# A change to a kernel

A Trainium2 kernel in Tile. Each change is traced through the code before it is run; then its result is given, and at the end why.

## The inputs

From the reference program:

~~~python
D_MODEL = 1024
BATCH = 1
SEQ = 1024
DEPTH = 1
CHUNK = 64
N_MEM = 256
GDN_HEAD_DIM = 128
GDN_WIDTH = D_MODEL
GDN_HEADS = GDN_WIDTH // GDN_HEAD_DIM
CONV_WIDTH = 4
GLA_HEADS = 4
GLA_KEY_WIDTH = D_MODEL // 2
GLA_VAL_WIDTH = D_MODEL
GLA_KEY_DIM = GLA_KEY_WIDTH // GLA_HEADS
GLA_VAL_DIM = GLA_VAL_WIDTH // GLA_HEADS
GLA_GATE_RANK = 16
GLA_GATE_TAU = 16.0
XATTN_HEADS = 4
XATTN_HEAD_DIM = D_MODEL // XATTN_HEADS
D_FF = 4 * D_MODEL
NORM_EPS = 1e-6
IN_SIZES = (GDN_WIDTH, GDN_WIDTH, GDN_WIDTH, GDN_WIDTH, GDN_HEADS, GDN_HEADS,
            GLA_KEY_WIDTH, GLA_KEY_WIDTH, GLA_VAL_WIDTH, GLA_VAL_WIDTH, GLA_GATE_RANK,
            D_MODEL, D_MODEL)
IN_WIDTH = 4 * GDN_WIDTH + 2 * GDN_HEADS + 2 * GLA_KEY_WIDTH + 2 * GLA_VAL_WIDTH + GLA_GATE_RANK + 2 * D_MODEL
kernel_name = "hybrid_gdn_gla_gated_merge_xattn_sqrelu"
_drawn_inputs = setup_inputs
def setup_inputs(seed: int = 0) -> dict:
    key = jax.random.key(seed)
    ks = iter(jax.random.split(key, 32))
    nrm = lambda shape, scale: jax.random.normal(next(ks), shape, jnp.float32) * scale
    gain = lambda n: 1.0 + nrm((DEPTH, n), 0.02)
    a_log = jnp.log(jax.random.uniform(next(ks), (DEPTH, GDN_HEADS), jnp.float32, 1.0, 16.0))
    dt = jnp.exp(jax.random.uniform(next(ks), (DEPTH, GDN_HEADS), jnp.float32, np.log(1e-3), np.log(1e-1)))
    dt_bias = dt + jnp.log(-jnp.expm1(-dt))
    return {
        "x": nrm((BATCH, SEQ, D_MODEL), 1.0),
        "mem": nrm((BATCH, N_MEM, D_MODEL), 1.0),
        "norm_mix_g": gain(D_MODEL),
        "w_in": nrm((DEPTH, D_MODEL, IN_WIDTH), D_MODEL ** -0.5),
        "gdn_conv_w": nrm((DEPTH, CONV_WIDTH, 3 * GDN_WIDTH), CONV_WIDTH ** -0.5),
        "gdn_a_log": a_log,
        "gdn_dt_bias": dt_bias,
        "gdn_norm_g": gain(GDN_HEAD_DIM),
        "gla_w_gate2": nrm((DEPTH, GLA_GATE_RANK, GLA_KEY_WIDTH), GLA_GATE_RANK ** -0.5),
        "gla_b_gate": nrm((DEPTH, GLA_KEY_WIDTH), 0.1),
        "gla_norm_g": gain(GLA_VAL_DIM),
        "w_branch_gdn": nrm((DEPTH, GDN_WIDTH, D_MODEL), GDN_WIDTH ** -0.5),
        "w_branch_gla": nrm((DEPTH, GLA_VAL_WIDTH, D_MODEL), GLA_VAL_WIDTH ** -0.5),
        "w_out": nrm((DEPTH, D_MODEL, D_MODEL), D_MODEL ** -0.5),
        "norm_xattn_g": gain(D_MODEL),
        "norm_mem_g": gain(D_MODEL),
        "xattn_wq": nrm((DEPTH, D_MODEL, D_MODEL), D_MODEL ** -0.5),
        "xattn_wk": nrm((DEPTH, D_MODEL, D_MODEL), D_MODEL ** -0.5),
        "xattn_wv": nrm((DEPTH, D_MODEL, D_MODEL), D_MODEL ** -0.5),
        "xattn_wo": nrm((DEPTH, D_MODEL, D_MODEL), D_MODEL ** -0.5),
        "norm_mlp_g": gain(D_MODEL),
        "mlp_w1": nrm((DEPTH, D_MODEL, D_FF), D_MODEL ** -0.5),
        "mlp_w2": nrm((DEPTH, D_FF, D_MODEL), D_FF ** -0.5),
        "norm_final_g": 1.0 + nrm((D_MODEL,), 0.02),
    }
def setup_inputs(seed=0):
    import zlib
    import numpy as np
    out = dict(_drawn_inputs(seed))
    spreads = {}
    factors = {'norm_mix_g': 3.325,
     'gdn_norm_g': 8.0,
     'gla_b_gate': 3.995,
     'gla_norm_g': 8.0,
     'norm_xattn_g': 8.0,
     'norm_mem_g': 8.0,
     'norm_mlp_g': 14.066,
     'norm_final_g': 8.426}
    for name, (base, spread) in spreads.items():
        noise = np.random.default_rng([zlib.crc32(name.encode()), seed]).standard_normal(out[name].shape)
        drawn = base * np.exp(spread * noise) if base else spread * noise
        out[name] = __import__('jax').numpy.asarray(drawn.astype(out[name].dtype))
    for name, factor in factors.items():
        out[name] = (out[name] * factor).astype(out[name].dtype)
    return out
~~~

## The kernel

This version passes the check below. Parts that the changes do not touch are left out, as marked.

~~~python
from collections import deque
from contextlib import ExitStack
import numpy as np
import concourse.bass as bass
import concourse.tile as tile
from concourse import mybir
from concourse.masks import make_identity
F32 = mybir.dt.float32
F32R = mybir.dt.float32r
AF = mybir.ActivationFunctionType
ALU = mybir.AluOpType
AX = mybir.AxisListType
MUL, ADD, SUB = ALU.mult, ALU.add, ALU.subtract
P = 128
D = 1024
T = 1024
NB = 8
MEM = 256
GH = 8
LH = 4
XH = 4
EPS = 1e-6
HALF = 512
NEG = -1.0e30
URGENT = 4000
NFILL = 5
EARLY = 2
def c3(t):
    return t.rearrange("p (c t) -> p c t", t=P)
def bcol(t, n):
    return t.rearrange("p (c t) -> p c t", t=1).broadcast_to([P, t.shape[1], n])
class Layer:
    def __init__(self, ctx, tc, a):
        self.ctx, self.tc, self.nc, self.a = ctx, tc, tc.nc, a
        self.n = 0
        self.dense = deque()
    def name(self, s):
        self.n += 1
        return f"{s}_{self.n}"
    def pool(self, ctx, name, side, bufs=1):
        return ctx.enter_context(self.tc.tile_pool(name=name, bufs=bufs, side=side, reuse_waits="tile"))
    def til(self, pool, shape, tag, dt=F32, bufs=None):
        kw = {} if bufs is None else {"bufs": bufs}
        return pool.tile(list(shape), dt, tag=tag, name=self.name(tag), **kw)
    def psd(self):
        return self.ps.tile([P, HALF], F32, tag="d", name=self.name("pd"), bufs=4)
    def pss(self):
        return self.ps.tile([P, HALF], F32, tag="s", name=self.name("ps"), bufs=4)
    def urgent(self):
        return self.tc.high_priority(offset=URGENT)
    def push(self, name, gen):
        self.dense.append((name, gen))
    def fill(self, n):
        while n > 0 and self.dense:
            try:
                next(self.dense[0][1])
                n -= 1
            except StopIteration:
                self.dense.popleft()
    def until(self, name):
        while any(k == name for k, _ in self.dense):
            self.fill(1)
    def drain(self):
        while self.dense:
            self.fill(1)
    def mm3(self, out, pairs):
        nc = self.nc
        n = len(pairs)
        for i, ((lh, ll), (rh, rl)) in enumerate(pairs):
            nc.tensor.matmul(out, lh, rh, start=(i == 0), stop=False)
            yield
            nc.tensor.matmul(out, lh, rl, start=False, stop=False)
            yield
            nc.tensor.matmul(out, ll, rh, start=False, stop=(i == n - 1))
            yield
    def all3(self, out, pairs):
        for _ in self.mm3(out, pairs):
            pass
    def pairs_fm(self, w, c0, act, half, m=P, ks=range(NB)):
        hi, lo = act[half]
        return [((w[0][:, k, c0:c0 + m], w[1][:, k, c0:c0 + m]), (hi[:, k, :], lo[:, k, :])) for k in ks]
    def pairs_tm(self, act, tb, w, ks=range(NB)):
        hi, lo = act[tb // 4]
        ts = slice((tb % 4) * P, (tb % 4 + 1) * P)
        return [((hi[:, k, ts], lo[:, k, ts]), (w[0][:, k, :], w[1][:, k, :])) for k in ks]
    def g_fm(self, getw, cols, act, evict, m=P, halves_first=False):
        w = getw()
        n = len(cols)
        for i in range(2 * n):
            j, half = (i % n, i // n) if halves_first else (i // 2, i % 2)
            pt = self.psd()
            yield from self.mm3(pt[:m], self.pairs_fm(w, cols[j], act, half, m))
            with self.urgent():
                evict(j, half, pt)
    def rsqrt(self, pool, v, n):
        nc = self.nc
        y = self.til(pool, [P, 8], "rs_y", bufs=2)[:, :n]
        t = self.til(pool, [P, 8], "rs_t", bufs=2)[:, :n]
        o = self.til(pool, [P, 8], "rs_o", bufs=3)[:, :n]
        nc.gpsimd.tensor_tensor(y, v, self.mhalf[:, :n], ALU.pow)
        nc.vector.tensor_tensor(t, y, y, MUL)
        nc.vector.tensor_tensor(t, t, v, MUL)
        nc.vector.tensor_scalar(t, t, -0.5, 1.5, MUL, ADD)
        nc.vector.tensor_tensor(o, y, t, MUL)
        return o
    def split(self, raw, hi, lo, lo_eng=None):
        nc = self.nc
        nc.scalar.activation(hi, raw, AF.Copy)
        (lo_eng or nc.gpsimd).tensor_tensor(lo, raw, hi.bitcast(F32), SUB)
    def wunit(self, wp, src, shape, lo_eng=None, bufs=2, raws=3):
        nc = self.nc
        with self.urgent():
            hi = self.til(wp, [P] + shape, "whi", F32R, bufs=bufs)
            lo = self.til(wp, [P] + shape, "wlo", F32R, bufs=bufs)
            st = shape[0] // 2
            for i in range(2):
                s = (slice(None), slice(i * st, (i + 1) * st))
                raw = self.til(wp, [P, st] + shape[1:], "raw", bufs=raws)
                nc.sync.dma_start(raw, src[s])
                self.split(raw, hi[s], lo[s], lo_eng)
        return hi, lo
    def transpose4(self, srcs):
        pt = self.pss()
        for i, s in enumerate(srcs):
            self.nc.tensor.transpose(pt[:, i * P:(i + 1) * P], s, self.ident)
        return pt
    def slot(self, name, shape=(2, NB, HALF), dt=F32R):
        pool = self.bp if name[0] == "A" else self.bp2
        return self.til(pool, (P,) + shape, name, dt, bufs=1)
    def act(self, name):
        t = self.slot(name)
        return t[:, 0], t[:, 1]
    def colsum(self, out, src, n):
        for i in range(n):
            self.nc.tensor.matmul(out[:, i:i + 1], src[:, i * P:(i + 1) * P], self.ones, start=True, stop=True)
    def rms_cols(self, pool, acc, n, scale=1.0 / D):
        pt = self.pss()
        self.colsum(pt, acc, n)
        v = self.til(pool, [P, 16], "n_v", bufs=2)[:, :n]
        self.nc.vector.tensor_scalar(v, pt[:, :n], scale, EPS, MUL, ADD)
        return self.rsqrt(pool, v, n)
    def rows_of(self, r, n):
        pt = self.pss()
        for i in range(n):
            self.nc.tensor.matmul(pt[:, i * P:(i + 1) * P], r[:, i:i + 1].broadcast_to([P, P]), self.ident,
                                  start=True, stop=True)
        return pt
    def sumsq_add(self, pool, acc, blk, src, eng, tag, bufs):
        nc = self.nc
        if blk == 0:
            nc.scalar.activation(acc, src, AF.Square)
            return
        q = self.til(pool, [P, HALF], tag, bufs=bufs)[:, :src.shape[1]]
        nc.scalar.activation(q, src, AF.Square)
        eng.tensor_tensor(acc, acc, q, ADD)
    def scaled_split(self, pool, src, g, rb, hi, lo, lo_eng, tag, bufs):
        q = self.til(pool, [P, HALF], tag, bufs=bufs)
        self.nc.vector.scalar_tensor_tensor(q, src, g, rb, MUL, MUL)
        self.split(q, hi, lo, lo_eng)
    def consts(self):
        nc, a = self.nc, self.a
        cp = self.cp = self.pool(self.ctx, "const", "left")
        self.ident = self.til(cp, [P, P], "ident")
        make_identity(self.tc.nc, self.ident)
        self.mhalf = self.til(cp, [P, 16], "mhalf")
        nc.vector.memset(self.mhalf, -0.5)
        self.ones = self.til(cp, [P, 1], "ones")
        nc.vector.memset(self.ones, 1.0)
        cols = self.til(cp, [P, 56], "cols")
        with self.urgent():
            nc.sync.dma_start(cols, a["cols"])
        self.g_mix, self.g_x = cols[:, 0:8], cols[:, 8:16]
        self.g_mem, self.g_mlp = cols[:, 16:24], cols[:, 24:32]
        self.b_gate, self.g_fin = cols[:, 32:36], cols[:, 48:56]
        self.a_log, self.dt_bias = cols[:, 39:40], cols[:, 40:41]
        gh = self.til(cp, [P, 3], "ghalf")
        nc.vector.tensor_scalar(gh, cols[:, 36:39], 0.5, None, MUL)
        self.g_gdn, self.g_gla = gh[:, 0:1], gh[:, 1:3]
        self.convw = self.til(cp, [P, 24, 4], "convw")
        nc.sync.dma_start(self.convw, a["convw"])
        self.tm = self.til(cp, [P, NB, 2, GH], "tm")
        self.geg = self.til(cp, [P, NB, GH], "geg")
        self.gneg = self.til(cp, [P, NB, GH], "gneg")
    def phase0(self, wp):
        nc, a = self.nc, self.a
        with ExitStack() as ctx:
            sp = self.pool(ctx, "p0", "right")
            mraw = self.til(sp, [P, NB, MEM], "mraw", bufs=1)
            mT = self.til(sp, [P, 2, NB, MEM], "mT", F32R, bufs=1)
            with self.urgent():
                for i in range(2):
                    nc.sync.dma_start(mraw[:, 4 * i:4 * i + 4], a["memT"][:, 4 * i:4 * i + 4])
                for k in range(NB):
                    g = self.g_mem[:, k:k + 1]
                    nc.scalar.activation(mT[:, 0, k], mraw[:, k], AF.Copy, scale=g)
                    nc.vector.scalar_tensor_tensor(mT[:, 1, k], mraw[:, k], g, mT[:, 0, k].bitcast(F32), MUL, SUB)
            xs = []
            def load_x(half):
                x = self.til(sp, [P, NB, HALF], "x", bufs=2)
                with self.urgent():
                    for k in range(0, NB, 2):
                        nc.sync.dma_start(x[:, k:k + 2], a["xT"][:, k:k + 2, half * HALF:(half + 1) * HALF])
                xs.append(x)
            def sums(src, w):
                acc = self.til(sp, [P, HALF], "acc", bufs=3)[:, :w]
                with self.urgent():
                    for k in range(NB):
                        self.sumsq_add(sp, acc, k, src[:, k], nc.vector, "sq", 2)
                return acc
            kv, rm = {}, []
            def project(which, u):
                if u == 0:
                    kv[which] = self.til(sp, [P, 2, NB, MEM], "kv", F32R, bufs=1)
                dst = kv[which]
                w = self.wunit(wp, a[which][u], [NB, 256], nc.vector)
                for j in range(2):
                    pt = self.psd()
                    js = slice(j * P, (j + 1) * P)
                    yield from self.mm3(pt[:, :MEM], [((w[0][:, k, js], w[1][:, k, js]),
                                                       (mT[:, 0, k], mT[:, 1, k])) for k in range(NB)])
                    o = u * 2 + j
                    with self.urgent():
                        nc.scalar.activation(dst[:, 0, o, :], pt[:, :MEM], AF.Copy)
                        nc.vector.tensor_tensor(dst[:, 1, o, :], pt[:, :MEM], dst[:, 0, o, :].bitcast(F32), SUB)
            def fold_q(h):
                kT = kv["wk"]
                w = self.wunit(wp, a["wqT"][h], [2, 1024], nc.vector)
                for fb in range(0, NB, 2):
                    pt = self.psd()
                    for j in range(2):
                        fs = slice((fb + j) * P, (fb + j + 1) * P)
                        yield from self.mm3(pt[:, j * MEM:(j + 1) * MEM],
                                            [((w[0][:, k, fs], w[1][:, k, fs]),
                                              (kT[:, 0, 2 * h + k, :], kT[:, 1, 2 * h + k, :])) for k in range(2)])
                    with self.urgent():
                        st = self.til(sp, [P, 2, MEM], "gst", bufs=3)
                        for j in range(2):
                            nc.vector.tensor_tensor(st[:, j, :], pt[:, j * MEM:(j + 1) * MEM], rm[1], MUL)
                        nc.sync.dma_start(self.Gd[h][:, fb:fb + 2, :], st)
            def fold_o(h):
                vT = kv["wv"]
                w = self.wunit(wp, a["wo"][h], [2, 1024])
                for mb in range(2):
                    ms = slice(mb * P, (mb + 1) * P)
                    for half in range(2):
                        pt = self.psd()
                        s = slice(half * HALF, (half + 1) * HALF)
                        yield from self.mm3(pt, [((vT[:, 0, 2 * h + k, ms], vT[:, 1, 2 * h + k, ms]),
                                                  (w[0][:, k, s], w[1][:, k, s])) for k in range(2)])
                        with self.urgent():
                            st = self.til(sp, [P, 2, MEM], "gst", bufs=3)
                            nc.scalar.activation(st.rearrange("p a b -> p (a b)"), pt, AF.Copy, scale=rm[0][:, mb:mb + 1])
                            for j in range(2):
                                nc.sync.dma_start(self.Ud[half * 2 + j][:, 2 * h + mb, :], st[:, j, :])
            def x_norm(half, acc):
                r = self.rms_cols(sp, acc, 4)
                self.fill(16)
                rb = self.rows_of(r, 4)
                hi, lo = self.hT[half]
                for k in range(NB):
                    with self.urgent():
                        self.scaled_split(sp, xs[half][:, k], self.g_mix[:, k:k + 1], rb, hi[:, k], lo[:, k],
                                          nc.gpsimd if k % 2 else nc.vector, "sx", 4)
            for u in range(4):
                self.push(f"K{u}", project("wk", u))
                if u == 1:
                    self.push_gate(wp, sp, 0, 2, "gst", 3, 3)
            for h in range(XH):
                self.push(f"Q{h}", fold_q(h))
            for u in range(4):
                self.push(f"V{u}", project("wv", u))
                self.push(f"O{u}", fold_o(u))
                if u == 1:
                    self.push_gate(wp, sp, 2, 2, "gst", 3, 3)
            self.fill(1)
            load_x(0)
            acc = [sums(xs[0], HALF)]
            self.until("K0")
            self.fill(1)
            load_x(1)
            self.fill(11)
            x_norm(0, acc[0])
            acc.append(sums(xs[1], HALF))
            macc = sums(mraw, MEM)
            self.until("K1")
            self.fill(8)
            x_norm(1, acc[1])
            self.until("g0")
            rm.append(self.rms_cols(sp, macc, 2))
            self.until("K2")
            pt = self.rows_of(rm[0], 2)
            rm.append(self.til(sp, [P, MEM], "rmb", bufs=1))
            nc.scalar.activation(rm[1], pt[:, :MEM], AF.Copy)
            self.drain()
    def log1p(self, e, w):
        nc = self.nc
        nc.scalar.activation(w, e, AF.Copy, bias=1.0)
        nc.vector.scalar_tensor_tensor(e, w, 1.0, e, SUB, SUB)
        nc.scalar.activation(w, w, AF.Ln)
        nc.vector.tensor_tensor(w, w, e, SUB)
    def g_small(self, wp, sp):
        nc = self.nc
        sm = self.sm = self.til(sp, [96, T], "sm", bufs=1)
        def evict(j, half, pt):
            nc.scalar.activation(sm[:, half * HALF:(half + 1) * HALF], pt[:96], AF.Copy)
        return self.g_fm(lambda: self.wunit(wp, self.a["w_small"], [NB, 96]), [0], self.hT, evict, m=96)
    def decay_rows(self, sp):
        nc, sm = self.nc, self.sm
        y = self.til(sp, [P, T], "g1")[:8]
        e = self.til(sp, [P, T], "g1")[:8]
        l = self.til(sp, [P, T], "g1")[:8]
        nc.scalar.activation(y, sm[0:8], AF.Identity, bias=self.dt_bias[:8])
        nc.scalar.activation(e, y, AF.Abs)
        nc.scalar.activation(e, e, AF.Exp, scale=-1.0)
        self.log1p(e, l)
        nc.vector.scalar_tensor_tensor(l, y, 0.0, l, ALU.max, ADD)
        na = self.til(sp, [P, 1], "na", bufs=1)[:8]
        nc.scalar.activation(na, self.a_log[:8], AF.Exp)
        nc.vector.tensor_scalar(l, l, na, -1.0, MUL, MUL)
        gb = self.til(sp, [P, T], "g1")[:64]
        nc.gpsimd.memset(gb, 0.0)
        nc.vector.tensor_tensor_scan(gb[0:8], self.mask[:8], l, 0.0, MUL, ADD)
        nc.sync.dma_start(self.gcd, gb[0:8])
        nc.scalar.activation(gb[32:40], sm[32:40], AF.Tanh, scale=0.5)
        nc.vector.tensor_scalar(gb[32:40], gb[32:40], 0.5, 0.5, MUL, ADD)
        return gb
    def decay_cols(self, gb):
        nc = self.nc
        pt = self.pss()
        for c in range(NB):
            nc.tensor.transpose(pt[:, c * 64:(c + 1) * 64], gb[:, c * P:(c + 1) * P], self.ident[:64, :64])
        nc.vector.tensor_copy(self.tm, pt.rearrange("p (a b c) -> p a b c", b=2, c=32)[:, :, :, 0:GH])
        nc.scalar.activation(self.geg, self.tm[:, :, 0], AF.Exp)
        nc.vector.tensor_scalar(self.gneg, self.geg, -1.0, None, MUL)
    def push_gla_qk(self, wp, sp, h):
        nc = self.nc
        qk = [self.til(sp, [P, T], "qk", bufs=3) for _ in range(2)]
        def evict(j, half, pt):
            nc.scalar.activation(qk[j][:, half * HALF:(half + 1) * HALF], pt, AF.Copy,
                                 scale=(float(P) ** -0.5, 1.0)[j])
        self.push(f"qk{h}", self.g_fm(lambda: self.wunit(wp, self.a["w_gla"][3 * h], [NB, 256]),
                                      [0, P], self.hT, evict))
        return qk
    def push_gla_v(self, wp, sp, h):
        nc = self.nc
        v = self.til(sp, [P, NB, 256], "v", bufs=1)
        def gen():
            w = self.wunit(wp, self.a["w_gla"][3 * h + 1], [NB, 256])
            for g in range(4):
                pt = self.psd()
                for j in range(2):
                    yield from self.mm3(pt[:, j * 256:(j + 1) * 256], self.pairs_tm(self.hT, g * 2 + j, w))
                with self.urgent():
                    nc.scalar.activation(v[:, g * 2:g * 2 + 2, :], pt.rearrange("p (a b) -> p a b", a=2), AF.Copy)
        self.push(f"v{h}", gen())
        return v
    def push_gla_r(self, wp, sp, h):
        nc = self.nc
        sr = self.til(sp, [P, 2, T], "sr", bufs=1)
        def evict(j, half, pt):
            s = slice(half * HALF, (half + 1) * HALF)
            th = self.til(sp, [P, HALF], "th", bufs=1)
            nc.scalar.activation(th, pt, AF.Tanh, scale=0.5)
            nc.vector.scalar_tensor_tensor(sr[:, j, s], th, 1.0, pt, ADD, MUL)
        self.push(f"r{h}", self.g_fm(lambda: self.wunit(wp, self.a["w_gla"][3 * h + 2], [NB, 256]),
                                     [0, P], self.hT, evict))
        return sr
    def gla_gate(self, sp, h):
        nc = self.nc
        zb = self.til(sp, [P, T], "g1")
        for half in range(2):
            s = slice(half * HALF, (half + 1) * HALF)
            pt = self.pss()
            nc.tensor.matmul(pt, self.w2g[:, h * P:(h + 1) * P], self.sm[:, s], start=True, stop=True)
            nc.scalar.activation(zb[:, s], pt, AF.Identity, bias=self.b_gate[:, h:h + 1])
        e = self.til(sp, [P, T], "g1")
        l = self.til(sp, [P, T], "g1")
        nc.scalar.activation(e, zb, AF.Abs)
        nc.scalar.activation(e, e, AF.Exp, scale=-1.0)
        self.log1p(e, l)
        nc.vector.scalar_tensor_tensor(l, zb, 0.0, l, ALU.min, SUB)
        bc = self.til(sp, [P, T], "bc", bufs=1)
        nc.vector.tensor_tensor_scan(bc, self.mask, l, 0.0, MUL, ADD)
        return bc
    def gla_prep(self, sp, qk, bc):
        nc = self.nc
        sc = 1.0 / 16.0
        qT, kT = qk
        c64 = lambda t: t.rearrange("p (c t) -> p c t", t=64)
        ext = lambda: self.til(sp, [P, T], "ex", bufs=4)
        qd, kd, xc = ext(), ext(), ext()
        nc.vector.tensor_tensor(c64(qd), c64(bc), c64(bc)[:, :, 32:33].broadcast_to([P, 16, 64]), SUB)
        nc.scalar.activation(kd, qd, AF.Exp, scale=-sc)
        nc.scalar.activation(qd, qd, AF.Exp, scale=sc)
        nc.vector.tensor_tensor(qd, qT, qd, MUL)
        nc.vector.tensor_tensor(kd, kT, kd, MUL)
        ref = c3(bc)[:, :, 63:64].broadcast_to([P, NB, 64])
        nc.vector.tensor_tensor(c3(xc)[:, :, 0:64], ref, c3(bc)[:, :, 0:64], SUB)
        nc.vector.tensor_tensor(c3(xc)[:, :, 64:128], c3(bc)[:, :, 64:128], ref, SUB)
        nc.scalar.activation(xc, xc, AF.Exp, scale=sc)
        nc.vector.tensor_tensor(c3(xc)[:, :, 0:64], c3(kT)[:, :, 0:64], c3(xc)[:, :, 0:64], MUL)
        nc.vector.tensor_tensor(c3(xc)[:, :, 64:128], c3(qT)[:, :, 64:128], c3(xc)[:, :, 64:128], MUL)
        ek = ext()
        nc.vector.tensor_tensor(c3(ek), c3(bc)[:, :, 127:128].broadcast_to([P, NB, P]), c3(bc), SUB)
        nc.scalar.activation(ek, ek, AF.Exp, scale=sc)
        nc.vector.tensor_tensor(kT, kT, ek, MUL)
        eb = ext()
        nc.scalar.activation(eb, bc, AF.Exp, scale=sc)
        nc.vector.tensor_tensor(qT, qT, eb, MUL)
        ge = self.til(sp, [P, NB], "ge", bufs=2)
        nc.vector.tensor_copy(ge, c3(eb)[:, :, 127])
        return qd, kd, xc, ge
    def gla_scores(self, sp, qd, kd, xc, kdec):
        nc = self.nc
        AT = self.til(sp, [P, NB, P], "AT", bufs=1)
        nc.gpsimd.memset(AT[64:128, :, 0:64], 0.0)
        for g in range(2):
            pt = self.pss()
            p3 = c3(pt)
            for j in range(4):
                o = (g * 4 + j) * P
                nc.tensor.matmul(p3[0:64, j, 0:64], kd[:, o:o + 64], qd[:, o:o + 64], start=True, stop=True)
                nc.tensor.matmul(p3[0:64, j, 64:128], xc[:, o:o + 64], xc[:, o + 64:o + 128], start=True, stop=True)
                nc.tensor.matmul(p3[64:128, j, 64:128], kd[:, o + 64:o + 128], qd[:, o + 64:o + 128],
                                 start=True, stop=True)
            gs = slice(g * 4, g * 4 + 4)
            nc.scalar.activation(AT[0:64, gs, :], p3[0:64], AF.Copy)
            nc.scalar.activation(AT[64:128, gs, 64:128], p3[64:128, :, 64:128], AF.Copy)
            nc.gpsimd.affine_select(AT[:, gs, :], AT[:, gs, :], pattern=[[0, 4], [1, P]],
                                    compare_op=ALU.is_ge, fill=0.0, base=0, channel_multiplier=-1)
        kdt = self.til(sp, [P, NB, P], "kdt", bufs=1)
        for g in range(2):
            pt = self.transpose4([kdec[:, (g * 4 + j) * P:(g * 4 + j + 1) * P] for j in range(4)])
            nc.scalar.activation(kdt[:, g * 4:g * 4 + 4, :], c3(pt), AF.Copy)
        return AT, kdt
    def gla_scan(self, sp, AT, kdt, qdec, v, ge, nfill):
        nc = self.nc
        ss = self.til(sp, [P, NB], "ss", bufs=2)
        o = self.til(sp, [P, NB, 256], "o", bufs=1)
        S = None
        for c in range(NB):
            if c < NB - 1:
                pk = self.pss()
                nc.tensor.matmul(pk[:, :256], kdt[:, c, :], v[:, c, :], start=True, stop=True)
            po = self.pss()
            nc.tensor.matmul(po[:, :256], AT[:, c, :], v[:, c, :], start=True, stop=(c == 0))
            if c > 0:
                nc.tensor.matmul(po[:, :256], qdec[:, c * P:(c + 1) * P], S, start=False, stop=True)
            if c < NB - 1:
                S2 = self.til(sp, [P, 256], "S", bufs=2)
                if c == 0:
                    nc.vector.tensor_copy(S2, pk[:, :256])
                else:
                    nc.vector.scalar_tensor_tensor(S2, S, ge[:, c:c + 1], pk[:, :256], MUL, ADD)
                S = S2
            nc.vector.tensor_copy(o[:, c, :], po[:, :256])
            jk = self.til(sp, [P, 256], "jk", bufs=1)
            nc.scalar.activation(jk, o[:, c, :], AF.Square, scale=1.0 / 16.0, accum_out=ss[:, c:c + 1])
            self.fill(nfill)
        vv = self.til(sp, [P, NB], "vv", bufs=2)
        nc.vector.tensor_scalar(vv, ss, 1.0, EPS, MUL, ADD)
        f = self.rsqrt(sp, vv, NB)
        for g in range(2):
            gs = slice(g * 4, g * 4 + 4)
            nc.vector.tensor_tensor(o[:, gs], o[:, gs], bcol(f[:, gs], 256), MUL)
        return o
    def gla_out(self, sp, h, o, sr):
        nc = self.nc
        for j in range(2):
            oT = self.til(sp, [P, T], "ex", bufs=4)
            for g in range(2):
                s = slice(g * HALF, (g + 1) * HALF)
                pt = self.transpose4([o[:, g * 4 + i, j * P:(j + 1) * P] for i in range(4)])
                nc.vector.scalar_tensor_tensor(oT[:, s], pt, self.g_gla[:, j:j + 1], sr[:, j, s], MUL, MUL)
            nc.sync.dma_start(self.obd[2 * h + j], oT)
    def phase_gla(self, wp):
        nc = self.nc
        with ExitStack() as ctx:
            sp = self.pool(ctx, "pgla", "right", bufs=3)
            self.w2g = self.til(sp, [96, 512], "w2g", bufs=1)
            nc.sync.dma_start(self.w2g, self.a["w2g"])
            self.mask = self.til(sp, [P, T], "mask", bufs=1)
            nc.gpsimd.memset(self.mask, 1.0)
            nc.gpsimd.memset(self.mask[:, 0:T:P], 0.0)
            self.push("small", self.g_small(wp, sp))
            qk = self.push_gla_qk(wp, sp, 0)
            self.until("small")
            self.fill(24)
            bc = self.gla_gate(sp, 0)
            gb = self.decay_rows(sp)
            self.until("qk0")
            for h in range(LH):
                prep = self.gla_prep(sp, qk, bc)
                v = self.push_gla_v(wp, sp, h)
                sr = self.push_gla_r(wp, sp, h)
                self.until(f"v{h}")
                if h == 0:
                    self.decay_cols(gb)
                self.fill(24)
                AT, kdt = self.gla_scores(sp, *prep[:3], qk[1])
                qdec, ge = qk[0], prep[3]
                self.until(f"r{h}")
                if h < LH - 1:
                    qk = self.push_gla_qk(wp, sp, h + 1)
# ... lines 505 to 507 left out
                if h < LH - 1:
                    self.until(f"qk{h + 1}")
                    bc = self.gla_gate(sp, h + 1)
                self.drain()
# ... lines 512 to 553 left out
    def sumsq(self, sp, pt, ss):
        for i in range(4):
            jk = self.til(sp, [P, P], "jk", bufs=1)
            self.nc.scalar.activation(jk, pt[:, i * P:(i + 1) * P], AF.Square, accum_out=ss[:, i:i + 1])
    def gdn_keys(self, sp, sq, h, st):
# ... lines 559 to 577 left out
        NT = st["NT"] = self.til(sp, [P, NB, P], "NT", bufs=2)
# ... lines 579 to 587 left out
    def gdn_queries(self, sp, sq, st):
        nc = self.nc
        k, q, dm = st["k"], st["q"], st["dm"]
        AT = st["AT"] = self.til(sq, [P, NB, P], "AT", bufs=2)
# ... lines 592 to 604 left out
    def gdn_subst(self, sp, sq, sts):
        nc = self.nc
        C = self.til(sq, [P, 32, 32], "X", bufs=2)
# ... lines 608 to 616 left out
        X = self.til(sq, [P, 32, 32], "X", bufs=2)
# ... lines 618 to 631 left out
        PT, PF = self.subPT, self.til(sp, [P, 16, P], "PF", bufs=1)
# ... lines 633 to 638 left out
    def gdn_inverse(self, sts, PF, nfill):
        nc = self.nc
        PT = self.subPT
# ... lines 642 to 648 left out
        for k in range(3):
            n, s = 96 - 32 * k, slice(32 + 32 * k, P)
            for NT, u, v in groups:
                pt = self.pss()
                for i in range(4):
                    Z = PT[:, v + i, s] if k == 0 else NT[:, u + i, s]
# ... lines 655 to 662 left out
    def gdn_v(self, sp, st):
        nc = self.nc
        v = st["v"] = self.til(sp, [P, NB, P], "v", bufs=2)
        for g in range(2):
            pt = self.transpose4([st["vT"][:, 4 * g + i, :] for i in range(4)])
            gs = slice(4 * g, 4 * g + 4)
            nc.vector.tensor_tensor(v[:, gs, :], c3(pt), bcol(st["vs"][:, gs], P), MUL)
# ... lines 670 to 718 left out
    def push_gdn_z(self, wp, sp, sq, h, st):
        nc = self.nc
        def evict(j, half, pt):
            if half == 0:
                st["sz"] = self.til(sq, [P, 32, 32], "X", bufs=2).rearrange("p a b -> p (a b)")
            s = slice(half * HALF, (half + 1) * HALF)
            th = self.til(sq, [P, HALF], "tg", bufs=3)
            nc.scalar.activation(th, pt, AF.Tanh, scale=0.5)
            nc.vector.scalar_tensor_tensor(st["sz"][:, s], th, 1.0, pt, ADD, MUL)
        self.push(f"z{h}", self.g_fm(lambda: self.wunit(wp, self.a["w_gdn"][4 * h + 3], [NB, P], raws=2),
                                     [0], self.hT, evict))
    def gdn_norm(self, sp, st):
        nc = self.nc
        v = st["v"]
        vv = self.til(sp, [P, NB], "vv", bufs=2)
        nc.vector.scalar_tensor_tensor(vv, st["ss"], 1.0 / P, st["eq"], MUL, ADD)
        f = self.rsqrt(sp, vv, NB)
        nc.vector.tensor_tensor(v, v, bcol(f, P), MUL)
    def gdn_out(self, h, st):
        nc = self.nc
        for g in range(2):
            s = slice(g * HALF, (g + 1) * HALF)
            pt = self.transpose4([st["v"][:, g * 4 + i, :] for i in range(4)])
            nc.vector.scalar_tensor_tensor(st["sz"][:, s], pt, self.g_gdn, st["sz"][:, s], MUL, MUL)
        nc.sync.dma_start(self.oad[h], st["sz"])
    def push_gate(self, wp, sp, i, n=1, tag="tg", tbufs=3, raws=2):
        nc, a = self.nc, self.a
        src = a["w_gate2"][i // 2] if n == 2 else a["w_gate"][i - 2 * EARLY]
        def evict(j, half, pt):
            t = self.til(sp, [P, HALF], tag, bufs=tbufs)
            nc.scalar.activation(t, pt, AF.Tanh, scale=0.5)
            nc.sync.dma_start(self.tgd[i + j][:, half * HALF:(half + 1) * HALF], t)
        self.push(f"g{i}", self.g_fm(lambda: self.wunit(wp, src, [NB, n * P], raws=raws), [j * P for j in range(n)],
                                     self.hT, evict, halves_first=n == 2))
    def phase_gdn(self, wp):
        nc, a = self.nc, self.a
        with ExitStack() as ctx:
# ... lines 756 to 761 left out
            def push_keys(hs):
                sts = [{}, {}]
                for h, st in zip(hs, sts):
                    st["k"] = self.til(sp, [P, NB, P], "k", bufs=4)
                    self.push_conv(wp, sp, sq, f"k{h}", GH + h, a["w_gdn"][4 * h], lambda acc, st=st: st["k"])
                return sts
# ... lines 768 to 772 left out
            for p in range(GH // 2):
# ... lines 774 to 778 left out
                    def out(acc, st=st):
                        st["vT"] = c3(acc)
                        return st["vT"]
                    self.push_conv(wp, sp, sq, f"v{h}", 2 * GH + h, a["w_gdn"][4 * h + 2], out)
                self.push_gdn_z(wp, sp, sq, hs[0], sts[0])
                self.push_gate(wp, sq, next(gates))
                self.push_gdn_z(wp, sp, sq, hs[1], sts[1])
                nxt = None
                if p < GH // 2 - 1:
                    nxt = push_keys((2 * p + 2, 2 * p + 3))
                self.push_gate(wp, sq, next(gates))
                self.until(f"k{hs[1]}")
                self.fill(8)
                if last:
# ... lines 793 to 801 left out
                PF = self.gdn_subst(sp, sq, sts)
                self.until(f"v{hs[0]}")
                self.gdn_queries(sp, sq, sts[0])
                self.fill(24)
                self.gdn_queries(sp, sq, sts[1])
                self.until(f"z{hs[0]}")
                self.gdn_v(sq, sts[0])
                self.fill(24)
# ... lines 810 to 816 left out
                last, sts = list(zip(hs, sts)), nxt
            self.push_gate(wp, sq, next(gates))
            self.fill(12)
            for h, st in last:
# ... lines 821 to 825 left out
    def load_T(self, pool, src, dst, ks=range(NB)):
        nc = self.nc
        for k in ks:
            for half in range(2):
                raw = self.til(pool, [P, HALF], "q", bufs=4)
                nc.sync.dma_start(raw, src[k][:, half * HALF:(half + 1) * HALF])
                self.split(raw, dst[half][0][:, k, :], dst[half][1][:, k, :], nc.vector)
# ... lines 833 to 846 left out
    def phase_merge(self, sp, obT):
        nc, a = self.nc, self.a
        oaT = [self.act("A0"), self.act("A1")]
        def load(src, tag, bufs):
            t = self.til(sp, [P, HALF], tag, bufs=bufs)
            nc.sync.dma_start(t, src)
            return t
        def hs(half):
            return slice(half * HALF, (half + 1) * HALF)
        def g_yb(u):
            w = self.wslot(a["w_bgla"][u], [NB, 256])
            for j in range(2):
                blk = 2 * u + j
                for half in range(2):
                    tb = load(self.tgd[8 + blk][:, hs(half)], "acc", 2)
                    pt = self.psd()
                    yield from self.mm3(pt, self.pairs_fm(w, j * P, obT, half))
                    with self.urgent():
                        nc.vector.scalar_tensor_tensor(tb, tb, 1.0, pt, ADD, MUL)
                        nc.sync.dma_start(self.m1d[blk][:, hs(half)], tb)
# ... lines 867 to 887 left out
        for u in range(3):
            self.until(f"yb{u}")
            self.load_T(sp, self.oad, oaT, range(3 * u, min(3 * u + 3, NB)))
        self.drain()
# ... lines 892 to 894 left out
        def gen(half, u):
            if half == 0 or u == 0:
                ws[u] = self.wslot(src[u], [NB, 256])
            for j in range(2):
                pt = self.psd()
                yield from self.mm3(pt, self.pairs_fm(ws[u], j * P, act, half))
                with self.urgent():
                    evict(2 * u + j, half, pt)
# ... lines 903 to 909 left out
        for half in range(2):
# ... lines 911 to 914 left out
        self.acc = [self.til(sp, [P, HALF], "acc", bufs=2) for _ in range(2)]
        def evict(blk, half, pt):
            if half not in h2:
                h2[half] = self.act(("A1", "B0")[half])
            xb = x1[:, blk, half * HALF:(half + 1) * HALF]
            hi, lo = h2[half]
            g = self.g_x[:, blk:blk + 1]
            nc.vector.scalar_tensor_tensor(xb, pt, 0.5, xb, MUL, ADD)
            nc.scalar.activation(hi[:, blk], xb, AF.Copy, scale=g)
            nc.vector.scalar_tensor_tensor(lo[:, blk], xb, g, hi[:, blk].bitcast(F32), MUL, SUB)
            self.sumsq_add(sp, self.acc[half], blk if half == 0 else (blk + 2) % NB, xb, nc.gpsimd, "q", 4)
        self.push_halves(a["w_out"], mT, evict)
        self.drain()
    def phase_attn(self, sp):
# ... lines 929 to 932 left out
        def scales(half):
            r = self.rms_cols(sp, self.acc[half], 4)
            rs[half] = self.til(sp, [P, 2, 4], "rsc", bufs=2)
            for i, f in enumerate((sc, -sc)):
                nc.vector.tensor_scalar(rs[half][:, i], r, f, None, MUL)
        def flush():
            h, g, ps = pend.pop()
            if g not in pT:
                pT[g] = self.act(("B1", "A1")[g])
            for mb in range(2):
                pt = self.transpose4([e[:, mb * P:(mb + 1) * P] for e in ps])
                k = 2 * h + mb
                nc.scalar.activation(pT[g][0][:, k, :], pt, AF.Copy)
                nc.vector.tensor_tensor(pT[g][1][:, k, :], pt, pT[g][0][:, k, :].bitcast(F32), SUB)
# ... lines 947 to 971 left out
        scales(0)
        self.until("S00")
        scales(1)
        self.drain()
        x2 = self.xT
        self.acc = [self.til(sp, [P, HALF], "acc", bufs=2) for _ in range(2)]
        def evict(blk, half, pt):
            xb = x2[:, blk, half * HALF:(half + 1) * HALF]
            nc.vector.tensor_tensor(xb, pt, xb, ADD)
            self.sumsq_add(sp, self.acc[half], blk if half == 0 else (blk + 2) % NB, xb, nc.gpsimd, "q", 4)
        self.push_halves(self.Ud, [pT[0], pT[1]], evict)
        self.fill(60)
        flush()
        self.until("H03")
        self.fill(24)
        self.h3 = {}
        self.norm_mlp(sp, 0, 24)
        self.drain()
    def norm_mlp(self, sp, half, n):
        nc = self.nc
        r = self.rms_cols(sp, self.acc[half], 4)
        self.fill(n)
        rb = self.rows_of(r, 4)
        hi, lo = self.h3[half] = self.act(("B0", "B1")[half])
        for k in range(NB):
            self.scaled_split(sp, self.xT[:, k, half * HALF:(half + 1) * HALF], self.g_mlp[:, k:k + 1], rb,
                              hi[:, k], lo[:, k], nc.gpsimd if k % 2 else nc.vector, "q", 4)
    def phase_mlp(self, sp):
# ... lines 1000 to 1018 left out
        def down(u, s, acc=None):
# ... lines 1020 to 1051 left out
        for i, s in enumerate(parts):
            accs.append(self.til(sp, [P, HALF], "acc", bufs=2)[:, :s.stop - s.start])
            self.push(f"f{i}", down(15, s, accs[i]))
            self.until(f"f{i - 1}")
            if i:
                self.fill(18)
# ... lines 1058 to 1079 left out
    def run(self):
        tc = self.tc
        self.ps = self.ctx.enter_context(tc.tile_pool(name="ps", bufs=4, space=bass.MemoryType.PSUM))
        dp = self.ctx.enter_context(tc.tile_pool(name="dram", bufs=1, space=bass.MemoryType.DRAM))
        dt = lambda shape, n: dp.tile(list(shape), F32, tag=n, name=n)
# ... lines 1085 to 1117 left out
def _units(w, cols, n):
    w = w[:, cols]
    width = w.shape[1] // n
    return np.ascontiguousarray(w.reshape(8, P, n, width).transpose(2, 1, 0, 3))
def _rows(w, n):
    r, c = w.shape
    return np.ascontiguousarray(w.reshape(n, r // n // P, P, c).transpose(0, 2, 1, 3))
def _layout(i):
# ... lines 1126 to 1130 left out
    A = {}
# ... lines 1132 to 1175 left out
def kernel(**inputs):
# ... lines 1177 to 1180 left out
    for name, v in _layout(inputs).items():
        arrays[f"in_{name}_dram"] = v
        a[name] = nc.dram_tensor(f"in_{name}_dram", v.shape, mybir.dt.from_np(v.dtype), kind="ExternalInput").ap()
    a["out"] = nc.dram_tensor("out_0_dram", (D, T), F32, kind="ExternalOutput").ap()
# ... lines 1185 to 1190 left out
~~~

## The check

Each version is built for the chip and then run in the instruction-level simulator with its race detector on. The run must end, and the outputs must be finite and agree with the reference within bounds. A version can fail by a data race, a semaphore race, a deadlock, NaN or inf, wrong values, a read of memory that it has not written, or a refusal by the build. The simulator fills memory that was never written with NaN and refuses most reads of bytes that still belong to an earlier tile. Tile gives a tile its slot at its first write; tiles of one tag take their slots in the order in which the code first writes them, while other ready work may be reordered; a deadlock over slots is found when the kernel is built.

## Change 1, to the kernel above

~~~diff
--- before.py
+++ after.py
@@ -59,7 +59,10 @@
                 self.dense.popleft()
     def until(self, name):
         while any(k == name for k, _ in self.dense):
-            self.fill(1)
+            try:
+                next(self.dense[0][1])
+            except StopIteration:
+                self.dense.popleft()
     def drain(self):
         while self.dense:
             self.fill(1)
@@ -252,9 +255,9 @@
                             nc.scalar.activation(st.rearrange("p a b -> p (a b)"), pt, AF.Copy, scale=rm[0][:, mb:mb + 1])
                             for j in range(2):
                                 nc.sync.dma_start(self.Ud[half * 2 + j][:, 2 * h + mb, :], st[:, j, :])
-            def x_norm(half, acc):
+            def x_norm(half, acc, n):
                 r = self.rms_cols(sp, acc, 4)
-                self.fill(16)
+                self.fill(n)
                 rb = self.rows_of(r, 4)
                 hi, lo = self.hT[half]
                 for k in range(NB):
@@ -263,7 +266,7 @@
                                           nc.gpsimd if k % 2 else nc.vector, "sx", 4)
             for u in range(4):
                 self.push(f"K{u}", project("wk", u))
-                if u == 1:
+                if u == 0:
                     self.push_gate(wp, sp, 0, 2, "gst", 3, 3)
             for h in range(XH):
                 self.push(f"Q{h}", fold_q(h))
@@ -276,15 +279,13 @@
             load_x(0)
             acc = [sums(xs[0], HALF)]
             self.until("K0")
+            x_norm(0, acc[0], 0)
             self.fill(1)
             load_x(1)
-            self.fill(11)
-            x_norm(0, acc[0])
             acc.append(sums(xs[1], HALF))
             macc = sums(mraw, MEM)
-            self.until("K1")
-            self.fill(8)
-            x_norm(1, acc[1])
+            self.fill(31)
+            x_norm(1, acc[1], 16)
             self.until("g0")
             rm.append(self.rms_cols(sp, macc, 2))
             self.until("K2")
~~~

### Trace

1. Hunks in order.
 - `until`: the `fill(1)` call becomes one bare `next` on the head generator, with `popleft` on `StopIteration`. No buffer is named; every phase but `phase_out` uses it.
 - `x_norm` gains `n` in place of 16 in its inner `fill`. It touches tags n_v, rs_y, rs_t, rs_o, sx, PSUM tag s and `self.hT[half]`.
 - `push_gate(wp, sp, 0, 2, "gst", 3, 3)` moves from after K1 to after K0. Tags whi, wlo, raw, gst and PSUM tag d are involved.
 - Driver: `x_norm(0, acc[0], 0)` moves directly after `until("K0")`. `fill(11)`, `until("K1")` and `fill(8)` go; `fill(31)` and `x_norm(1, acc[1], 16)` come in.

2. The `until` hunk. In `fill`, a `StopIteration` pops the head and leaves `n` at 1, so the loop goes on and runs one step of the next generator. The old `until("K0")` therefore left the following generator one step in. The new one stops at the pop.
 Can `self.dense[0]` be taken on an empty queue? The loop condition is that some entry bears the name, so the queue is non-empty at each `next`.
 Is the last evict traced before the pop? In `g_fm` the code after the final yield runs `evict(j, half, pt)` and then returns. That is inside the same `next` that raises `StopIteration`, so the named results are complete on return.

3. The queue is now K0, g0, K1, K2, K3, Q0 to Q3, V0, O0, V1, O1, g2, V2, O2, V3, O3.
 The suspicion is that g0 reads `hT`, which phase0 itself writes, and now stands second. A matmul of g0 traced before the `scaled_split` of its half would read unwritten bytes, because Tile draws a read-after-write edge only from an earlier traced write.

4. Counts for g0. `push_gate` with n=2 gives cols [0, 128] and `halves_first=True`. `i` runs 0..3 with `(j, half) = (i % 2, i // 2)`: (0,0), (1,0), (0,1), (1,1). Each is 8 pairs times 3 matmuls, one yield after each matmul, hence 24 steps. Steps 1 to 48 read half 0; step 49 issues the first read of half 1.

5. Half 0 first.
 - `self.fill(1)` runs K0 step 1: wunit, psd, one matmul.
 - `load_x(0)` and `sums` follow, and `until("K0")` runs K0's remaining steps and its pop. g0 has run nothing, by step 2. Under the old `until`, its first matmul would have been traced here, ahead of the norm.
 - `x_norm(0, acc[0], 0)`: `fill(0)` does not enter its loop. `rows_of` and eight `scaled_split` calls write `hi[:, k]` and `lo[:, k]` for k 0..7, all columns of half 0.
 - `self.fill(1)` is g0 step 1, which reads hT[0] after all of those writes. The question closes for half 0.

6. Half 1. After `load_x(1)`, `sums` and macc, `fill(31)` brings g0 to step 32: 24 of (0,0) and 8 of (1,0). Inside `x_norm(1, ..., 16)`, `rms_cols` is traced and `fill(16)` reaches step 48.
 Does step 48 touch half 1? Step 48 executes the 24th matmul of (1,0) and yields. The evict of (1,0), the next `psd()` and the call `self.pairs_fm(w, cols[j], act, half, m)` with half=1 all belong to step 49. `rows_of` and the eight splits of half 1 come next, and step 49 runs in `self.until("g0")`. The count lands exactly on the boundary, with nothing to spare.

7. Could a different head generator absorb part of 1+31+16? Only g0 is at the head, with 96 steps, so all 48 are its own. The arithmetic of step 6 stands.

8. Operands of `x_norm(0)` at its new place. `acc[0]` is written by `sums(xs[0], HALF)` before `until("K0")`, `xs[0]` by `load_x(0)`, and `g_mix` by the consts DMA. For half 1, `xs[1]` and `acc[1]` are appended before `x_norm(1, ...)`. macc needs mraw, loaded at the start.

9. Slots in phase0.
 - Tag x has 2 buffers for two tiles.
 - acc has 3 buffers for acc0, acc1 and macc.
 - rs_o has 3 buffers, written in order r0, r1, rm[0]; rm[0] stays live to the O folds and no fourth `rsqrt` occurs in phase0.
 - whi and wlo have 2 buffers: K0, g0, K1. K1's slot needs K0's matmuls, which depend on mT only. K2 needs g0's matmuls, which need hT[1], which needs x1, acc1 and r1; none of these takes a slot from K2.
 - gst has 3 buffers: g0's four tiles are each released by their DMA to `tgd`, before any Q fold writes gst.
 - PSUM tag s has 4 buffers. In x_norm, the column tile is consumed by the `tensor_scalar` before `rows_of` fills the next, and rb is released by its eight reads.
 No cycle appears.

10. Shape of gst: the gate tile is [128, 512] fp32, 2048 bytes; the fold tile [128, 2, 256] is also 2048 bytes. The space is unchanged, because only the trace order moves.

11. rm and rmb. `rm.append(self.rms_cols(sp, macc, 2))` comes after g0, as before. `until("K2")` now runs K1 and K2. rm[1] is written before `drain`, so Q0, whose evict reads `rm[1]`, begins after K3 with rm[1] set. K0 sets `kv["wk"]` at u=0, and K1 to K3 share that tile. `fold_q` follows K3.

12. Other callers of `until` each trace one step fewer. gla: `until("small")`, `until("qk0")`, `until(f"v{h}")` and `until(f"r{h}")` precede readers of results completed by the named generator. attn: `scales(1)` after `until("S00")` is now traced earlier relative to the queue, which is the safe direction. merge: `load_T` after `yb{u}` reads oad, not a generator's result. `until("H03")` then `norm_mlp` reads half 0 sums, finished within H03.

13. In the printed lines, gdn shares tag X (2 buffers) among C, X and both `sz` tiles. Fewer steps can only delay the first write of a later `sz`, after C and X. Whether a hidden fill count in gdn_scan, phase_gdn or the end of phase_mlp leaned on the extra step cannot be settled, as those lines are left out. The printed `until(f"z{hs[0]}")` and `until(f"v{hs[0]}")` finish the generators whose results the code after them reads.

14. Hardware legality: no new instruction or operand is introduced. The same matmuls, activations and DMAs are traced in another order, so bank and engine rules meet nothing new. Cross-engine edges come from Tile's tracking of the traced order, and that order holds by steps 5 and 6.

15. Weighing: the riskiest access is g0's read of hT[1] at step 49. It is closed by `x_norm(1, acc[1], 16)` ending its fill at step 48 before the splits, together with the new `until` that gives g0 no early step. No printed line leads to a failure, so the forecast is that the version passes, with a small reserve for the hidden fill counts.

Verdict before the run: it passes the check (chance of passing: 91 in 100).

### Result

The version passed the check.

## Why change 1 passed

A near version read memory that it had not written, or went out of bounds:

~~~text
RuntimeError: Attempt to read data for sbuf tensor A0_10_133 (id: 15) accessed memory that's uninitialized
~~~

From that version to this one:

~~~diff
--- before.py
+++ after.py
@@ -60,5 +60,8 @@
     def until(self, name):
         while any(k == name for k, _ in self.dense):
-            self.fill(1)
+            try:
+                next(self.dense[0][1])
+            except StopIteration:
+                self.dense.popleft()
     def drain(self):
         while self.dense:
~~~

The easiest break is g0, now second in the queue, because it reads `hT`, which `x_norm` writes in the same phase. A read traced before its write gets no edge to wait on; that follows from the code and from how Tile tracks accesses.

The new `until` closes it: on `StopIteration` it pops K0 and stops. g0's first matmul therefore comes from `self.fill(1)`, after `x_norm(0, acc[0], 0)` has written half 0. Then 1 + 31 + 16 = 48 steps cover (0,0) and (1,0), 24 each. Step 49, the first to read half 1, follows the splits of `x_norm(1, acc[1], 16)`.

The near version differs only in `self.fill(1)` inside `until`. That call pops K0 with `n` still 1 and so runs g0's first matmul before `x_norm(0, ...)`. The message, an uninitialized read of `A0_10_133`, fits: likely `hT[0]`, whose allocation is left out. By count its fills would also have reached 1 + 1 + 31 + 16 = 49 and read half 1 early (not run, as the run stopped at A0).

The old `until` was harmless in the first kernel because g0 stood behind K1. Its extra step fell there after half 0 was normed, and only 1 + 8 + 16 = 25 steps ran before half 1's splits.

On a chip. No chip run of this version is shown, and a pass in the simulator leaves that open.

The trace in hindsight. The forecast was right. Step 5 decided it, with steps 2 and 6: the pop without an extra step, then 48 steps exactly. The near run bears out step 5.

Step 12 is false in "each trace one step fewer". Where the named generator is last in the queue, the old `fill(1)` popped it, found `self.dense` empty and ended, so nothing changes: `until("qk0")`, with only small and qk0 pushed, is such a call.

Step 12's `until("H03")` claim and step 13's order for tag X rested on left-out lines; the pass shows no fault there in the simulator.

To carry over. When a generator that reads a buffer is moved ahead in a hand-stepped queue, count every step it gets before that buffer's writes are traced, including any step the popping helper gives the next generator.
